# A change to a kernel

A Trainium2 kernel in Tile for eight cores. Each change is traced through the code before it is run; then its result is given, and at the end why.

## The inputs

From the reference program:

~~~python
D_MODEL = 2048
BATCH = 1
SEQ = 256
DEPTH = 2
N_MIXERS = 2
HEAD_DIM = 128
N_QK_HEADS = D_MODEL // HEAD_DIM
N_V_HEADS = 2 * N_QK_HEADS
QK_DIM = N_QK_HEADS * HEAD_DIM
V_DIM = N_V_HEADS * HEAD_DIM
GDN_CONV_DIM = 2 * QK_DIM + V_DIM
GDN_PROJ_DIM = GDN_CONV_DIM + V_DIM + 4 * N_V_HEADS
SHORT_CONV_WIDTH = 5
CHUNK = 64
CONF_WIDTH = 31
FFN_HIDDEN = (8 * D_MODEL + 3 * 256 - 1) // (3 * 256) * 256
N_GDN_LAYERS = (DEPTH + 1) // 2
N_CONF_LAYERS = DEPTH // 2
RMS_EPS = 1e-6
LN_EPS = 1e-5
L2_EPS = 1e-6
kernel_name = "hybrid_gdn_conformer_encoder"
_drawn_inputs = setup_float32
def setup_float32(seed: int = 0) -> dict:
    key = jax.random.key(0)
    ks = iter(jax.random.split(key, 32))
    f32 = jnp.float32
    nrm = lambda shape, s: jax.random.normal(next(ks), shape, f32) * s
    D = D_MODEL
    dt = jnp.exp(jax.random.uniform(next(ks), (N_GDN_LAYERS, 2, N_V_HEADS), f32,
                                    float(np.log(1e-3)), float(np.log(1e-1))))
    return {
        "x": nrm((BATCH, SEQ, D), 1.0),
        "c": nrm((BATCH, D), 1.0),
        "ada_w": nrm((DEPTH, D, 6 * D), 0.5 * D ** -0.5),
        "ada_b": nrm((DEPTH, 6 * D), 0.02),
        "norm_w": 1.0 + nrm((DEPTH, 4, D), 0.1),
        "gdn_in_w": nrm((N_GDN_LAYERS, D, GDN_PROJ_DIM), D ** -0.5),
        "gdn_conv_w": nrm((N_GDN_LAYERS, SHORT_CONV_WIDTH, GDN_CONV_DIM), SHORT_CONV_WIDTH ** -0.5),
        "gdn_A_log": jnp.log(jax.random.uniform(next(ks), (N_GDN_LAYERS, 2, N_V_HEADS), f32, 1.0, 16.0)),
        "gdn_dt_bias": dt + jnp.log(-jnp.expm1(-dt)),
        "gdn_norm_w": 1.0 + nrm((N_GDN_LAYERS, HEAD_DIM), 0.1),
        "gdn_out_w": nrm((N_GDN_LAYERS, V_DIM, D), V_DIM ** -0.5),
        "cf_pw1_w": nrm((N_CONF_LAYERS, D, 2 * D), D ** -0.5),
        "cf_pw1_b": nrm((N_CONF_LAYERS, 2 * D), 0.02),
        "cf_dw_w": nrm((N_CONF_LAYERS, CONF_WIDTH, D), CONF_WIDTH ** -0.5),
        "cf_dw_b": nrm((N_CONF_LAYERS, D), 0.02),
        "cf_ln_w": 1.0 + nrm((N_CONF_LAYERS, D), 0.1),
        "cf_ln_b": nrm((N_CONF_LAYERS, D), 0.02),
        "cf_pw2_w": nrm((N_CONF_LAYERS, D, D), D ** -0.5),
        "cf_pw2_b": nrm((N_CONF_LAYERS, D), 0.02),
        "ffn_in_w": nrm((DEPTH, D, 2 * FFN_HIDDEN), D ** -0.5),
        "ffn_out_w": nrm((DEPTH, FFN_HIDDEN, D), FFN_HIDDEN ** -0.5),
    }
def setup_float32(seed=0):
    import zlib
    import numpy as np
    out = dict(_drawn_inputs(seed))
    spreads = {}
    factors = {'cf_pw1_b': 5.313, 'cf_dw_b': 3.037, 'cf_ln_b': 5.366, 'cf_pw2_b': 3.136}
    for name, (base, spread) in spreads.items():
        noise = np.random.default_rng([zlib.crc32(name.encode()), seed]).standard_normal(out[name].shape)
        drawn = base * np.exp(spread * noise) if base else spread * noise
        out[name] = __import__('jax').numpy.asarray(drawn.astype(out[name].dtype))
    for name, factor in factors.items():
        out[name] = (out[name] * factor).astype(out[name].dtype)
    return out
def setup_inputs():
    return {k: jnp.asarray(v).astype(jnp.bfloat16) for k, v in setup_float32(0).items()}
~~~

## The kernel

This version passes the check below. Parts that the changes do not touch are left out, as marked.

~~~python
import numpy as np
import ml_dtypes
import concourse.bass as bass
from concourse import mybir
BF = mybir.dt.bfloat16
F32 = mybir.dt.float32
ALU = mybir.AluOpType
ACT = mybir.ActivationFunctionType
AX = mybir.AxisListType
GROUPS = [list(range(8))]
RING = 8
def input_shard_spec():
    return {}
def _consts():
    p = np.arange(128)
    d, t = p // 64, p % 64
    c = {}
    same = d[:, None] == d[None, :]
    tj = np.arange(64)
    lv = []
    for s in (1, 2, 4, 8, 16, 32):
        blk = (t[:, None] // (2 * s)) == (tj[None, :] // (2 * s))
# ... lines 23 to 44 left out
    on = [np.repeat((d == k).astype(np.float32)[:, None], 128, 1) for k in range(2)]
    bfs += [tri_incl, tri_strict, on[0], on[1], ms]
    c["bf"] = np.concatenate(bfs, axis=1).astype(ml_dtypes.bfloat16)
    G = ((p[:, None] // 64 == p[None, :] // 64) & (p[:, None] % 16 == p[None, :] % 16)).astype(np.float32) / 2048
# ... lines 49 to 56 left out
def kernel(tc, ins, outs):
    nc = tc.nc
    V, S, P, T = nc.vector, nc.scalar, nc.gpsimd, nc.tensor
# ... lines 60 to 68 left out
    with tc.sbuf_pool(name="cp", bufs=1) as cp, tc.sbuf_pool(name="wp", bufs=RING) as wp, \
# ... lines 70 to 73 left out
        def nosync(later, earlier):
            tc.add_manual_dep(later.ins, earlier.ins.name,
                              mybir.DependencyInfo(mybir.DependencyClass.NoSync, mybir.DependencyReason.DATA), reason="order")
        def pf():
            return psf.tile([128, 512], F32, name="pf", tag="pf")
        def ps(dt=F32):
            return psp.tile([128, 512] if dt == F32 else [128, 1024], dt, name="ps", tag="ps")
        wdmas = []
        def wload(dst, src):
            i = nc.sync.dma_start(out=dst, in_=src)
            tile_dmas[-1].append(i)
            if len(wdmas) >= 8:
                tc.add_manual_dep(i.ins, wdmas[-3].ins.name,
                                  mybir.DependencyInfo(mybir.DependencyClass.Sync, mybir.DependencyReason.DATA),
                                  reason="throttle")
            wdmas.append(i)
        tile_dmas = []
        def gate(first, n, instr):
            for t in range(first + RING, first + RING + n):
                if t < len(tile_dmas):
                    for i in tile_dmas[t]:
                        tc.add_manual_dep(i.ins, instr.ins.name,
                                          mybir.DependencyInfo(mybir.DependencyClass.Sync, mybir.DependencyReason.DATA),
                                          reason="gate")
        def wtile():
            tile_dmas.append([])
            return wp.tile([128, 4224], BF, name="wt", tag="wt")
        def load_cols(w, off, n=256):
            t = wtile()
            v = t[:, 0:16 * n].rearrange("p (k c) -> p k c", k=16)
            src = w[:, bass.ds(off, n)].rearrange("(k p) c -> p k c", p=128)
            for hh in range(2):
                wload(v[:, hh * 8:hh * 8 + 8, :], src[:, hh * 8:hh * 8 + 8, :])
            return v
        def load_rows(w, row0, nk, last=128):
            t = wtile()
            v = t[:, 0:nk * 2048].rearrange("p (k c) -> p k c", k=nk)
            for kk in range(nk):
                r = last if kk == nk - 1 else 128
                wload(v[0:r, kk, :], w[bass.ds(row0 + kk * 128, r), :])
            return v
        warm = cp.tile([128, 512], BF, name="warm")
        warm_set = V.memset(warm[:], 0.0)
        c16 = cp.tile([16, 128], BF, name="c16")
        S.dma_start(out=c16[:], in_=c[0].rearrange("(k p) -> k p", p=128))
        cbf = cp.tile([128, cst["bf"].shape[1]], BF, name="cbf")
        S.dma_start(out=cbf[:, 0:128], in_=cbf_d[:, 0:128])
        rows = cp.tile([128, 128], BF, name="rows")
# ... lines 122 to 124 left out
        ROW_CONV = {}
# ... lines 126 to 130 left out
        dtb = cp.tile([128, 4], BF, name="dtb")
        alg = cp.tile([128, 4], BF, name="alg")
# ... lines 133 to 137 left out
        def load_adarows(i):
            brow[i] = cp.tile([128, 6, 256], BF, name=f"brow{i}", tag="brow", bufs=2)
            nwrow[i] = cp.tile([128, 4, 256], BF, name=f"nwrow{i}", tag="nwrow", bufs=2)
            if i == 0:
                nosync(V.memset(brow[i][:], 0.0), warm_set)
                nosync(V.memset(nwrow[i][:], 0.0), warm_set)
            else:
                P.memset(brow[i][:], 0.0)
                P.memset(nwrow[i][:], 0.0)
            a = S.dma_start(out=brow[i][0:1], in_=ada_b[i:i + 1, :].rearrange("o (v c) -> o v c", v=6)[:, :, bass.ds(pids * 256, 256)])
            b = [S.dma_start(out=nwrow[i][q * 32:q * 32 + 1], in_=norm_w[i:i + 1, :, bass.ds(pids * 256, 256)]) for q in range(4)]
            return [a] + b
        load_adarows(0)
        ROW_DW = []
# ... lines 152 to 156 left out
        ROWV = {}
# ... lines 158 to 163 left out
        late_small.append(S.dma_start(out=rows[r0:r0 + 1, :], in_=ins["gdn_norm_w"][0:1, :]))
# ... lines 165 to 171 left out
        def load_ada(i, v):
            ada_tiles[i, v] = load_cols(ada_w[i], v * 2048 + pid * 256)
# ... lines 174 to 179 left out
        ss0 = cp.tile([128, 4], F32, name="ss0")
        mh2 = cp.tile([128, 2], F32, name="mh2")
        P.memset(mh2[:], -0.5)
        one0 = cp.tile([128, 1], F32, name="one0")
        P.memset(one0[:], 0.0)
        P.memset(one0[0:1], 1.0)
        r0_ = cp.tile([128, 2], F32, name="r0_")
# ... lines 187 to 190 left out
        cond = cp.tile([128, 16], BF, name="cond")
        cond_act = S.activation(cond[:], pst[:, 0:16], ACT.Silu)
        nosync(cond_act, sil0)
        cond32 = cp.tile([128, 16, 32], BF, name="cond32")
        V.tensor_copy(out=cond32[:], in_=cond[:].unsqueeze(2).to_broadcast([128, 16, 32]))
        pwm = psa.tile([128, 512], F32, name="pwm", tag="pa")
# ... lines 197 to 208 left out
        cf = cp.tile([128, cst["f32"].shape[1]], F32, name="cf")
# ... lines 210 to 218 left out
        Gm = cf[:, 0:128]
# ... lines 220 to 251 left out
        KIND = {0: ("B", 1), 1: ("A", 1), 2: ("G", 1), 3: ("B", 2), 4: ("A", 2), 5: ("G", 2)}
        NW = {1: 0, 2: 1, 4: 2, 5: 3}
        def ada_rows(vs, tagn, tiled=True, after=None, dafter=None):
            nr = 128 if tiled else 1
            row = cp.tile([nr, len(vs), 256], BF, name=f"row{tagn}", tag="row")
            for n, (i, v) in enumerate(vs):
                w = ada_tiles[i, v]
                if tiled:
                    pr = psa.tile([128, 512], F32, name="pa", tag="pa") if n == 2 else pf()
                    for kk in range(4):
                        for q in range(4):
                            k = kk * 4 + q
                            mm = T.matmul(pr[q * 32:q * 32 + 32, 0:256], lhsT=cond32[:, k, :], rhs=w[:, k, :],
                                     start=(kk == 0), stop=(kk == 3), tile_position=(0, q * 32))
                            if after is not None:
                                nosync(mm, after)
                else:
                    pr = ps()
                    for k in range(16):
                        T.matmul(pr[0:1, 0:256], lhsT=cond[:, k:k + 1], rhs=w[:, k, :], start=(k == 0), stop=(k == 15))
                if v in NW:
                    t1 = s2.tile([nr, 256], F32, name="t1" if tiled else "t1a", tag="t1")
                    r_ = V.scalar_tensor_tensor(out=t1[:], in0=pr[0:nr, 0:256], scalar=one0[0:nr], in1=brow[i][0:nr, v, :], op0=ALU.add, op1=ALU.add)
                    last_row = V.tensor_tensor(out=row[:, n, :], in0=t1[:], in1=nwrow[i][0:nr, NW[v], :], op=ALU.mult)
                else:
                    r_ = last_row = V.tensor_tensor(out=row[:, n, :], in0=pr[0:nr, 0:256], in1=brow[i][0:nr, v, :], op=ALU.add)
                if dafter is not None and (n >= 2 or not tiled):
                    nosync(r_, dafter)
            return row, last_row
        def ada_gather(rl, tagn):
            row = rl[0]
            tiled = row.shape[0] == 128
            vt = cp.tile([32 if tiled else 8, row.shape[1], 256], BF, name=f"vt{tagn}", tag="vt")
            src = row[::32] if tiled else row[:]
            with tc.collective(replica_groups=GROUPS, shared_outs=[vt[:]], sems=1) as cc:
                inc = cc.remote_dma_broadcast_einops(
                    vt[:].rearrange("r v c -> r (v c)"), src.rearrange("r v c -> r (v c)"),
                    remote_sem=cc.sems[0], repeat="R o f -> S (R o) f")
                cc.wait_inc(cc.sems[0], inc, acquire=[vt[:]])
            return vt
        def ada_bcast(vs, vt, after=None, pe_after=None):
            for n, (i, v) in enumerate(vs):
                pb = psa.tile([128, 512], F32, name="pbm", tag="pa") if n == 2 else pf()
# ... lines 295 to 299 left out
                m = cp.tile([128, 512], BF, name=f"mod{k}{b}", tag=f"mod{k}{b}")
                bc = S.copy(out=m[:], in_=pb[:])
                if after is not None:
                    nosync(bc, after)
                mods[i, k, b] = m
        xres = cp.tile([128, 512], F32, name="xres")
        ssx = [cp.tile([128, 4], F32, name=f"ssx{h}") for h in range(3)]
        P.memset(ssx[2][:], 0.0)
        def x_sumsq():
            for hf in range(2):
                sl = slice(hf * 256, hf * 256 + 256)
                junk = s2.tile([128, 256], F32, name="junk")
                V.scalar_tensor_tensor(out=junk[:], in0=xres[:, sl], scalar=1.0, in1=xres[:, sl], op0=ALU.mult, op1=ALU.mult, accum_out=ssx[hf][:, 3:4])
        last_tr = [None]
        def gather_h(mk, bias):
            hts, pts = [], []
            for hf in range(2):
                pt = ps()
                for jj in range(2):
                    sl = slice(hf * 256 + jj * 128, hf * 256 + jj * 128 + 128)
                    T.matmul(pt[:, jj * 128:jj * 128 + 128], lhsT=bias[:, sl], rhs=ident, start=(jj == 0), stop=False, skip_group_check=True)
                pts.append(pt)
            hs = [s2.tile([128, 8, 128], BF, name="h0a"), s2.tile([128, 8, 128], BF, name="h0b"), s2.tile([128, 8, 256], BF, name="hT1")]
            with tc.collective(replica_groups=GROUPS, shared_outs=[h[:] for h in hs], sems=3) as cc:
                incs = []
                for hf in range(2):
                    pt = pts[hf]
                    for jj in range(2):
                        hb = mk(hf, jj)
                        last_tr[0] = T.matmul(pt[:, jj * 128:jj * 128 + 128], lhsT=hb, rhs=ident, start=False, stop=True, skip_group_check=True)
                        if hf == 0:
                            own = s2.tile([128, 128], BF, name=f"own0{jj}")
                            if jj == 0:
                                S.copy(out=own[:], in_=pt[:, 0:128])
                            else:
                                V.tensor_copy(out=own[:], in_=pt[:, 128:256])
                            incs.append(cc.remote_dma_broadcast_einops(hs[jj][:], own[:], remote_sem=cc.sems[jj], repeat="R p f -> S p R f"))
                    if hf == 1:
                        own = s2.tile([128, 256], BF, name="own1")
                        S.copy(out=own[:], in_=pt[:, 0:256])
                        incs.append(cc.remote_dma_broadcast_einops(hs[2][:], own[:], remote_sem=cc.sems[2], repeat="R p f -> S p R f"))
                for j in range(3):
                    cc.wait_inc(cc.sems[j], incs[j], acquire=[hs[j][:]])
            v = lambda ap: ap.rearrange("c r (a g p) -> c r a g p", a=2, g=4)
            return [[v(hs[0][:]), v(hs[1][:])], [v(hs[2][:, :, 0:128]), v(hs[2][:, :, 128:256])]]
        KS = (0, 2, 4, 6, 1, 3, 5, 7) + tuple(range(8, 16))
        def hmov(hts, k):
            hf, g, j = k // 8, (k % 8) // 2, k % 2
            return hts[hf][j][:, :, :, g, :].rearrange("c r a p -> c a r p")
        mids = []
        def keep_warm(n, after=None):
            p = pf()
            for _ in range(n):
                w = T.matmul(p[:], lhsT=warm[:, 0:128], rhs=warm[:], start=True, stop=True)
                if after is not None:
                    nosync(w, after)
        def boundary(ysend, i, b, nxt=None, extra=None, mid=None, kw=(0, 3), g=None):
            psum = [ps(), ps(), ps()]
            pg = psa.tile([128, 512], F32, name="pg", tag="pa")
            gy = s2.tile([128, 512], F32, name="gy")
            nst = 1 if nxt is None else 4
            T.matmul(pg[:, 0:nst], lhsT=ones_f[0:1, :], rhs=eps4[:, 0:nst], start=True, stop=False)
            pieces = ((0, 0, 256), (1, 0, 128), (1, 128, 128))
            yrs = [(g4p if j == 0 else g2p).tile([128, 8, n], BF, name=f"yr{j}", tag="g4" if j == 0 else "g2") for j, (_, _, n) in enumerate(pieces)]
            with tc.collective(replica_groups=GROUPS, shared_outs=[y[:] for y in yrs], sems=3) as cc:
                incs = [cc.remote_dma_broadcast_einops(
                    yrs[j][:], ysend[j][:].rearrange("t a g c -> t (a g) c"), remote_sem=cc.sems[j],
                    rearrange="R (S p) e c -> S (e p) R c", sizes={"p": 16}) for j in range(3)]
                for j in range(3):
                    cc.wait_inc(cc.sems[j], incs[j], acquire=[yrs[j][:]])
            if kw[0]:
                keep_warm(kw[0])
            for j, (hf, c0, n) in enumerate(pieces):
                o = psum[j][:, 0:n]
                if extra is not None:
                    T.matmul(o, lhsT=sel[hf], rhs=extra[:, c0:c0 + n], start=True, stop=False, skip_group_check=True)
                for rr in range(8):
                    sm = T.matmul(o, lhsT=ident, rhs=yrs[j][:, rr, :], start=(rr == 0 and extra is None), stop=(rr == 7), skip_group_check=True)
                    if j == 2 and rr == 0 and g:
                        gate(*g, sm)
                if j == 0:
                    keep_warm(kw[1], after=sm)
                sl = slice(hf * 256 + c0, hf * 256 + c0 + n)
                junk = s2.tile([128, 256], F32, name="junk2")
                gy_op = V.tensor_tensor(out=gy[:, sl], in0=o, in1=mods[i, "G", b][:, sl], op=ALU.mult)
                nosync(S.activation(junk[:, 0:n], o, ACT.Square, accum_out=ssx[j][:, 0:1]), gy_op)
                if nxt is not None:
                    junk3 = s2.tile([128, 256], F32, name="junk")
                    V.scalar_tensor_tensor(out=junk3[:, 0:n], in0=xres[:, sl], scalar=2.0, in1=gy[:, sl], op0=ALU.mult, op1=ALU.mult, accum_out=ssx[j][:, 1:2])
                    junk4 = s2.tile([128, 256], F32, name="junk4")
                    if j < 2:
                        S.activation(junk4[:, 0:n], gy[:, sl], ACT.Square, accum_out=ssx[j][:, 2:3])
                    else:
                        V.scalar_tensor_tensor(out=junk4[:, 0:n], in0=gy[:, sl], scalar=1.0, in1=gy[:, sl], op0=ALU.mult, op1=ALU.mult, accum_out=ssx[j][:, 2:3])
            for j in range(3):
                last_pg = T.matmul(pg[:, 0:nst], lhsT=Gm, rhs=ssx[j][:, 0:nst], start=False, stop=(j == 2))
                nosync(last_pg, sm)
            if nxt is not None:
                keep_warm(9, after=last_pg)
            mv = s2.tile([128, 4], F32, name="mv")
            V.tensor_copy(out=mv[:, 0:nst], in_=pg[:, 0:nst])
            r1 = s2.tile([128, 1], F32, name="r1")
            P.tensor_tensor(out=r1[:], in0=mv[:, 0:1], in1=mhalf, op=ALU.pow)
            if nxt is None:
                xo = s2.tile([128, 512], BF, name="hb")
# ... lines 405 to 408 left out
            mw = s2.tile([128, 2], F32, name="mw")
            V.scalar_tensor_tensor(out=mw[:, 0:1], in0=mv[:, 2:3], scalar=r1[:], in1=mv[:, 1:2], op0=ALU.mult, op1=ALU.add)
            mw1 = V.scalar_tensor_tensor(out=mw[:, 1:2], in0=mw[:, 0:1], scalar=r1[:], in1=mv[:, 3:4], op0=ALU.mult, op1=ALU.add)
            r2 = s2.tile([128, 1], F32, name="r2")
            P.tensor_tensor(out=r2[:], in0=mw[:, 1:2], in1=mhalf, op=ALU.pow)
            nosync(V.scalar_tensor_tensor(out=xres[:], in0=gy[:], scalar=r1[:], in1=xres[:], op0=ALU.mult, op1=ALU.add), mw1)
            hb = s2.tile([128, 512], BF, name="hb")
            def mk(hf, jj):
                sl = slice(hf * 256 + jj * 128, hf * 256 + jj * 128 + 128)
                V.scalar_tensor_tensor(out=hb[:, sl], in0=xres[:, sl], scalar=r2[:], in1=mods[nxt[0], "A", nxt[1]][:, sl], op0=ALU.mult, op1=ALU.mult)
                return hb[:, sl]
            hts = gather_h(mk, mods[nxt[0], "B", nxt[1]])
            if mid is not None:
                mids.append(mid(last_tr[0]))
            x_sumsq()
            return hts
        def out_proj(lhsTs, wrow, split=False):
            ys = []
            nk = len(lhsTs)
            n = 0
            def mm(p, o0, ncol, k, a, c0, first):
                lt = lhsTs[k]
                T.matmul(p[:, o0:o0 + ncol], lhsT=lt[:, a * 128:a * 128 + 128], rhs=wrow(k)[:, c0:c0 + ncol],
                         start=first, stop=(k == nk - 1), skip_group_check=True)
            def evac(dst, p):
                nonlocal n
                if n % 2 == 0:
                    V.tensor_copy(out=dst, in_=p)
                else:
                    S.copy(out=dst, in_=p)
                n += 1
            y = g4p.tile([128, 2, 4, 256], BF, name="ys0", tag="g4")
            units = [(a, cb) for a in range(2) for cb in range(2)]
            pp = {}
            for kp in ([range(0, nk // 2), range(nk // 2, nk)] if split else [range(nk)]):
                for a, cb in units:
                    if (a, cb) not in pp:
                        pp[a, cb] = ps()
                    for k in kp:
                        for e in range(2):
                            mm(pp[a, cb], e * 256, 256, k, a, cb * 512 + e * 256, k == 0 and e == 0)
                    if kp[-1] == nk - 1:
                        evac(y[:, a, cb * 2:cb * 2 + 2, :].rearrange("t g c -> t (g c)"), pp[a, cb][:])
            ys.append(y)
            for ch in range(2):
                y = g2p.tile([128, 2, 4, 128], BF, name=f"ys{ch + 1}", tag="g2")
                for a in range(2):
                    p = ps()
                    for k in range(nk):
                        for g in range(4):
                            mm(p, g * 128, 128, k, a, 1024 + g * 256 + ch * 128, k == 0 and g == 0)
                    evac(y[:, a].rearrange("t g c -> t (g c)"), p[:])
                ys.append(y)
            return ys
        rl = ada_rows([(0, 1), (0, 0)], "0a", tiled=False, dafter=last_vx)
        tc.add_manual_dep(first_held.ins, rl[1].ins.name,
                          mybir.DependencyInfo(mybir.DependencyClass.Sync, mybir.DependencyReason.DATA), reason="gate")
        vt0 = ada_gather(rl, "0a")
        xTa = [s2.tile([128, 4, 256], BF, name="h0a"), s2.tile([128, 4, 256], BF, name="h0b")]
        xTb = s2.tile([128, 8, 256], BF, name="hT1")
        def xT(k0, n):
            return xTb[:, k0 - 8:k0 - 8 + n] if k0 >= 8 else xTa[k0 // 4][:, k0 % 4:k0 % 4 + n]
# ... lines 471 to 481 left out
        pab = psa.tile([128, 1024], BF, name="pab", tag="pa")
# ... lines 483 to 485 left out
        pwm2 = psa.tile([128, 512], F32, name="pwm2", tag="pa")
        for _ in range(6):
            T.matmul(pwm2[:], lhsT=warm[:, 0:128], rhs=warm[:], start=True, stop=True)
        ab0 = cp.tile([128, 2, 8, 2], F32, name="ab0")
# ... lines 490 to 499 left out
        def hmov0(k):
            return xT(k, 1)[:, 0]
        pv = ps(BF)
        T.transpose(pv[:, 0:128], rows[:], ident)
        chv = cp.tile([128, 128], F32, name="chv")
        V.tensor_copy(out=chv[:], in_=pv[:, 0:128])
        selba = cp.tile([128, 4, 4], F32, name="selba")
        V.tensor_copy(out=selba[:], in_=ident.rearrange("p (t h) -> p t h", t=4)[:, :, bass.ds(pidv * 4, 4)])
        def build_diag(dst, col):
            n = dst.shape[1]
            for i0 in range(0, n, 4):
                m = min(4, n - i0)
                P.tensor_tensor(out=dst[:, i0:i0 + m], in0=ident.unsqueeze(1).to_broadcast([128, m, 128]),
                                in1=chv[:, col + i0:col + i0 + m].unsqueeze(2).to_broadcast([128, m, 128]), op=ALU.mult)
        diag5 = sp.tile([128, 2, 5, 128], BF, name="diag5", tag="diag5")
# ... lines 515 to 517 left out
        for m2 in range(2):
            dv = g4p.tile([128, 2, 5, 128], BF, name=f"diagv{m2}", tag="g4")
# ... lines 520 to 522 left out
        def vec_b(ap, n):
            return ap.unsqueeze(2).to_broadcast([128, n, 64])
        halves = (slice(0, 8), slice(8, 16))
        dirs = (slice(0, 64), slice(64, 128))
        def flat(ap):
            return ap.rearrange("p u j -> p (u j)")
# ... lines 529 to 531 left out
        bfm = g2p.tile([128, 256], F32, name="bfm", tag="g2")
# ... lines 533 to 538 left out
        bav = sp.tile([128, 2, 4, 4], F32, name="bav")
# ... lines 540 to 546 left out
        def le0(*a, **k):
            r = S.activation(*a, **k)
            nosync(r, tab0)
            e0.append(r)
            return r
        nA = sp.tile([128, 4], F32, name="nA")
        le0(nA[:], alg[:], ACT.Exp)
        sx = sp.tile([128, 2, 4, 4], F32, name="sx")
        V.tensor_scalar(out=sx[:, 0], in0=bav[:, 0], scalar1=-1.0, scalar2=None, op0=ALU.mult)
        V.tensor_tensor(out=sx[:, 1], in0=bav[:, 1], in1=dtb[:].unsqueeze(1).to_broadcast([128, 4, 4]), op=ALU.add)
        sxa = sp.tile([128, 2, 4, 4], F32, name="sxa")
# ... lines 558 to 561 left out
        gg = sp.tile([128, 16], F32, name="gg")
        V.scalar_tensor_tensor(out=gg[:].rearrange("p (n h) -> p n h", n=4), in0=sx[:, 1], scalar=-1.0,
                               in1=nA[:].unsqueeze(1).to_broadcast([128, 4, 4]), op0=ALU.mult, op1=ALU.mult)
        beta = sp.tile([128, 16], F32, name="beta")
# ... lines 566 to 569 left out
        raw = g4p.tile([128, 8, 260], BF, name="raw", tag="raw", bufs=1)
        P.memset(raw[:], 0.0)
        ksil = g2p.tile([128, 2, 256], BF, name="ksil", tag="g2")
        qsil = sp.tile([128, 2, 256], BF, name="qsil")
        vrep = sp.tile([128, 4, 4, 2, 64], BF, name="vrep")
        zs = sp.tile([128, 4, 256], BF, name="zs")
        def proj(wt, m, p=None):
            p = pf() if p is None else p
            for k in range(16):
                T.matmul(p[:, 0:256], lhsT=wt[:, k, m * 128:m * 128 + 128], rhs=hmov0(k), start=(k == 0), stop=(k == 15))
            return p
        def conv_one(n, key, wt, m):
            p = proj(wt, m)
            S.copy(out=raw[:, n, 2:258], in_=p[:, 0:256])
            if n in (2, 3):
                acc = s2.tile([128, 256], F32, name=f"dacc{n % 2}")
# ... lines 586 to 591 left out
            pc_ = ps() if n < 2 else psa.tile([128, 512], F32, name="pcv", tag="pa")
# ... lines 593 to 604 left out
        def le(*a, **k):
            r = S.activation(*a, **k)
            nosync(r, tab1)
            le_ops.append(r)
            return r
        ggb = sp.tile([128, 2, 16], BF, name="ggb")
        V.tensor_copy(out=ggb[:, 0], in_=gg[:])
        V.tensor_tensor(out=ggb[:, 1], in0=gg[:], in1=ggb[:, 0], op=ALU.subtract)
        rs_ = [g2p.tile([128, 2, 8, 64], BF, name=f"rs{h}", tag="g2") for h in range(2)]
        dec = g2p.tile([128, 16, 64], BF, name="dec", tag="g2")
        def decay(dst, tri, rh, h):
            p = ps()
            for w in range(2):
                for d in range(2):
                    T.matmul(p[dirs[d], :], lhsT=tri[dirs[d], dirs[d]], rhs=flat(rh[dirs[d], w]), start=(w == 0), stop=(w == 1), skip_group_check=True)
            le(flat(dst[:, halves[h]]), p[:], ACT.Exp)
# ... lines 621 to 623 left out
        sq = g2p.tile([128, 2, 256], BF, name="sq", tag="g2")
        V.tensor_tensor(out=sq[:], in0=ksil[:], in1=ksil[:], op=ALU.mult)
        kr = g2p.tile([128, 2, 4, 2, 64], BF, name="kr", tag="g2")
        rn = g2p.tile([128, 2, 256], BF, name="rn", tag="g2")
        lnt = g2p.tile([128, 512], F32, name="lnt", tag="g2")
# ... lines 629 to 639 left out
        db = g2p.tile([128, 16, 64], BF, name="db", tag="g2")
# ... lines 641 to 645 left out
        ecol = sp.tile([128, 64], F32, name="ecol")
# ... lines 647 to 649 left out
        beg = sp.tile([128, 16], F32, name="beg")
        V.tensor_tensor(out=beg[:], in0=beta[:], in1=eg, op=ALU.mult)
        Lc = g2p.tile([128, 16, 64], BF, name="Lc", tag="g2")
# ... lines 653 to 661 left out
        def mlevel(i, eng):
            M = g2p.tile([128, 16, 64], BF, name="Mlev", tag="mlev", bufs=6)
            for h in halves:
                eng.tensor_tensor(out=M[:, h], in0=Lc[:, h], in1=mlev[i].unsqueeze(1).to_broadcast([128, 8, 64]), op=ALU.mult)
            return M
        identb = eyec.unsqueeze(1).to_broadcast([128, 8, 64])
        Ms = [mlevel(0, V), mlevel(1, V)]
        X = g2p.tile([128, 16, 64], BF, name="Xt", tag="g2")
        Y = g2p.tile([128, 16, 64], BF, name="Yt", tag="g2")
        P1 = g2p.tile([128, 16, 64], BF, name="P1t", tag="g2")
        def bmm(p, A, B, h, acc=False):
            for u in range(8):
                for d in range(2):
                    pr = dirs[d]
                    T.matmul(p[pr, u * 64:u * 64 + 64], lhsT=A[pr, h * 8 + u, :], rhs=B[pr, h * 8 + u, :],
                             start=not acc, stop=True, skip_group_check=acc)
# ... lines 678 to 684 left out
        decT = g2p.tile([128, 16, 64], BF, name="decT", tag="g2")
# ... lines 686 to 692 left out
        egd = g2p.tile([128, 16, 64], BF, name="egd", tag="g2")
        V.tensor_tensor(out=egd[:], in0=vec_b(eg, 16), in1=eyec.unsqueeze(1).to_broadcast([128, 16, 64]), op=ALU.mult)
        ktok = g2p.tile([128, 8, 128], BF, name="ktok", tag="g2")
# ... lines 696 to 701 left out
        def silu_late(op):
            for l in le_ops:
                nosync(op, l)
            return op
        Ms += [mlevel(i, P) for i in range(2, 6)]
        kbg = g4p.tile([128, 16, 128], BF, name="kbg", tag="g4")
        ktl = g4p.tile([128, 16, 128], BF, name="ktl", tag="g4")
# ... lines 709 to 712 left out
        cdI = [g2p.tile([128, 8, 128], BF, name=f"cdI{d}", tag="mlev", bufs=6) for d in range(2)]
# ... lines 714 to 718 left out
        def mY(lev, h):
            p = ps()
            bmm(p, Ms[lev], Y, h)
            S.activation(flat(P1[:, halves[h]]), p[:], ACT.Copy, scale=-1.0)
        def uY(lev, h):
            p = ps()
            bmm(p, X, P1, h)
            return V.tensor_tensor(out=flat(Y[:, halves[h]]), in0=flat(Y[:, halves[h]]), in1=p[:], op=ALU.add)
        def uX(lev, h):
            if lev == 5:
                return
            p2 = ps()
            if h == 0:
                for d in range(2):
                    T.matmul(p2[dirs[d], :], lhsT=ident[dirs[d], dirs[d]], rhs=flat(X[dirs[d], halves[h]]), start=True, stop=False, skip_group_check=True)
            bmm(p2, P1, X, h, acc=(h == 0))
            if h == 0:
                S.copy(out=flat(X[:, halves[h]]), in_=p2[:])
            else:
                V.tensor_tensor(out=flat(X[:, halves[h]]), in0=flat(X[:, halves[h]]), in1=p2[:], op=ALU.add)
# ... lines 739 to 749 left out
        vtok = g4p.tile([128, 16, 128], BF, name="vtok", tag="g4")
# ... lines 751 to 760 left out
        with tc.high_priority():
            wT = g4p.tile([128, 16, 128], BF, name="wT", tag="g4")
            for h in range(2):
                pw_ = [ps(), ps()]
                for u in range(8):
                    for d in range(2):
                        T.matmul(pw_[d][:, u * 64:u * 64 + 64], lhsT=kbg[dirs[d], h * 8 + u], rhs=Y[dirs[d], h * 8 + u], start=True, stop=True)
                for d in range(2):
                    S.activation(wT[:, halves[h], dirs[d]], pw_[d][:].rearrange("p (u j) -> p u j", u=8), ACT.Copy, scale=-1.0)
            vnew = g4p.tile([128, 4, 4, 128], BF, name="vnew", tag="g4")
            Sst = [g4p.tile([128, 4, 4, 128], BF, name=f"Sst{d}", tag="g4") for d in range(2)]
            vps = {}
            def u_mm(s):
                vps[s] = ps()
                for h in range(4):
                    for d in range(2):
                        ch = (s, 3 - s)[d]
                        T.matmul(vps[s][dirs[d], h * 128:h * 128 + 128], lhsT=Y[dirs[d], ch * 4 + h, :],
                                 rhs=vtok[dirs[d], ch * 4 + h], start=(h == 0), stop=(s == 0), skip_group_check=True)
            u_mm(0)
            u_mm(1)
            for s in range(4):
                ch = (s, 3 - s)
                vp = vps[s]
                for hp in range(2):
                    if s > 0:
                        for h in (hp * 2, hp * 2 + 1):
                            for d in range(2):
                                T.matmul(vp[dirs[d], h * 128:h * 128 + 128], lhsT=wT[:, ch[d] * 4 + h, d * 64:d * 64 + 64],
                                         rhs=Sst[d][:, ch[d], h], start=False, stop=True, skip_group_check=True)
                    for d in range(2):
                        pr = dirs[d]
                        dst = vnew[pr, ch[d], hp * 2:hp * 2 + 2].rearrange("p h e -> p (h e)")
                        src_ = vp[pr, hp * 256:hp * 256 + 256]
                        if d == 0:
                            last_vnew = V.tensor_copy(out=dst, in_=src_)
                        else:
                            S.copy(out=dst, in_=src_)
                if s < 3:
                    sps = [ps(), ps()]
                    if s > 0:
                        for hp in range(2):
                            for d in range(2):
                                for h in (hp * 2, hp * 2 + 1):
                                    T.matmul(sps[d][:, h * 128:h * 128 + 128], lhsT=cdI[d][:, (s - 1) * 4 + h], rhs=Sst[d][:, ch[d], h],
                                             start=(h == 0), stop=False, skip_group_check=True)
                    for hp in range(2):
                        for h in (hp * 2, hp * 2 + 1):
                            for d in range(2):
                                T.matmul(sps[d][:, h * 128:h * 128 + 128], lhsT=ktl[dirs[d], ch[d] * 4 + h], rhs=vnew[dirs[d], ch[d], h],
                                         start=(h == 0 and s == 0), stop=True, skip_group_check=True)
                        for d in range(2):
                            nx = ch[d] + (1 if d == 0 else -1)
                            dst = Sst[d][:, nx, hp * 2:hp * 2 + 2].rearrange("p h e -> p (h e)")
                            src_ = sps[d][:, hp * 256:hp * 256 + 256]
                            if d == 1:
                                S.copy(out=dst, in_=src_)
# ... lines 818 to 823 left out
        AT = g2p.tile([128, 16, 64], BF, name="AT", tag="g2")
        p = pf()
        for n in range(4):
            for m in range(2):
# ... lines 828 to 833 left out
        qg = [g2p.tile([128, 16, 64], BF, name=f"qg{d}", tag="g2") for d in range(2)]
        qv = qsil[:].rearrange("p m (n j) -> p n m j", j=64)
        for d in range(2):
            for h in range(2):
                p = pf()
                T.matmul(p[:], lhsT=ones_bf[dirs[d], :], rhs=flat(egd[dirs[d], halves[h]]), start=True, stop=True)
                for m in range(2):
                    V.tensor_tensor(
# ... lines 842 to 844 left out
        sqq = g2p.tile([128, 2, 256], BF, name="sqq", tag="g2")
        V.scalar_tensor_tensor(out=sqq[:], in0=qsil[:], scalar=128 * 128 * 1e-6, in1=qsil[:], op0=ALU.mult, op1=ALU.mult)
        for m in range(4):
            p = proj(gt["z0"] if m < 2 else gt["z1"], m % 2, psa.tile([128, 512], F32, name="pz", tag="pa") if m % 2 == 0 else ps())
            sl_ = silu_late(S.activation(zs[:, m, :], p[:, 0:256], ACT.Silu))
        tab2 = S.preload_act_table_set("natural_log_exp_and_others")
        nosync(tab2, sl_)
        zg = g4p.tile([128, 4, 256], F32, name="zg", tag="g4")
        V.tensor_scalar(out=zg[:], in0=zs[:], scalar1=chv[:, ROWV["gn"]:ROWV["gn"] + 1], scalar2=None, op0=ALU.mult)
        og = g2p.tile([128, 4, 256], BF, name="og", tag="g2")
        for hp in range(2):
            p2 = ps()
            for hh in range(2):
                T.matmul(p2[:, hh * 256:hh * 256 + 256], lhsT=ones_bf, rhs=sqq[:, hp, :], start=(hh == 0), stop=False, skip_group_check=True)
            p = ps()
            for hh in range(2):
                h = hp * 2 + hh
                for n in range(4):
                    u = n * 4 + h
                    o = p[:, hh * 256 + n * 64:hh * 256 + n * 64 + 64]
                    T.matmul(o, lhsT=vnew[:, n, h], rhs=AT[:, u], start=True, stop=False)
                    if n > 0:
                        T.matmul(o, lhsT=Sst[0][:, n, h], rhs=qg[0][:, u], start=False, stop=(n == 3))
                    if n < 3:
                        last_o = T.matmul(o, lhsT=Sst[1][:, n, h], rhs=qg[1][:, u], start=False, stop=True)
            o2 = g2p.tile([128, 512], BF, name=f"o2{hp}", tag="g2")
            sq_o = S.activation(o2[:], p[:], ACT.Square)
            if hp == 0:
                nosync(tab2, sq_o)
            T.matmul(p2[:], lhsT=ones_bf, rhs=o2[:], start=False, stop=True, skip_group_check=True)
            ro = g2p.tile([128, 512], F32, name=f"ro{hp}", tag="g2")
            nosync(S.activation(ro[:], p2[:], ACT.Ln, bias=eps_q, scale=1.0 / 128), tab2)
            last_exp = S.activation(ro[:], ro[:], ACT.Exp, scale=-0.5)
            nosync(last_exp, tab2)
            pz = g2p.tile([128, 512], F32, name=f"pz{hp}", tag="g2")
            V.tensor_tensor(out=pz[:], in0=zg[:, hp * 2:hp * 2 + 2].rearrange("p h t -> p (h t)"), in1=p[:], op=ALU.mult)
            last_og = V.tensor_tensor(out=og[:, hp * 2:hp * 2 + 2].rearrange("p h t -> p (h t)"), in0=ro[:], in1=pz[:], op=ALU.mult)
        vt = ada_gather(ada_rows([(0, 2), (0, 4), (0, 3), (0, 5)], "0b", after=last_o, dafter=last_og), "0b")
        xq = cp.tile([128, 512], BF, name="xq")
# ... lines 884 to 888 left out
        nosync(V.tensor_copy(out=xres[:], in_=xq[:]), last_vnew)
        x_sumsq()
        ys = out_proj([og[:, h, :] for h in range(4)], lambda k: go[k // 2][:, k % 2, :], split=True)
        nosync(S.preload_act_table_set("silu_and_others"), last_exp)
        ada_bcast([(0, 2), (0, 4), (0, 3), (0, 5)], vt, last_vnew)
        for e in load_adarows(1):
            nosync(e, last_silu)
        def load_ffn(i):
            w = ins["ffn_in_w"][i]
            wr = w.rearrange("(k p) (t c) -> p k t c", p=128, t=2)
            tiles = {}
            for k0 in range(0, 16, 3):
                nk = min(3, 16 - k0)
                t = wtile()
                v = t[:, 0:nk * 1408].rearrange("p (k t c) -> p k t c", k=nk, t=2)
                for kk in range(nk):
                    wload(v[:, kk], wr[:, KS[k0 + kk], :, bass.ds(pid * 704, 704)])
                    tiles[KS[k0 + kk]] = v[:, kk]
            return tiles
# ... lines 908 to 921 left out
        def ffn(i, wi, wo, hts, g=None):
            accs = [ps() for _ in range(4)] + [pf() for _ in range(2)]
            def col(b, t):
                return 640 if b == 5 else b * 128 + t * 768
# ... lines 926 to 935 left out
            hid = g4p.tile([128, 6, 256], BF, name="hid", tag="g4")
            lo, hi = slice(0, 64), slice(64, 128)
            def act(c, dst, b, src):
                S.activation(sgs[c % 3][dst, :], accs[b][src, 0:256], ACT.Silu)
            sgs = [s2.tile([128, 256], F32, name=f"sg{c}") for c in range(3)]
# ... lines 941 to 958 left out
        ys = ffn(0, wi0, wo0, hts, (go_at, 2))
# ... lines 960 to 964 left out
        pb2 = cp.tile([8, 256], BF, name="pb2")
        S.dma_start(out=pb2[:], in_=ins["cf_pw2_b"][0].rearrange("(r c) -> r c", r=8))
# ... lines 967 to 974 left out
        ND = (9, 6)
        for m in range(2):
            for t0 in range(ND[m], 31, 8):
                nt = min(8, 31 - t0)
                dt = g2p.tile([128, 8, 128], BF, name=f"ddw{m}{t0}", tag="mlev" if t0 < 28 else "g2", bufs=6 if t0 < 28 else None)
# ... lines 980 to 984 left out
        hb_g = sp.tile([128, 2], F32, name="hb_g")
        V.tensor_scalar(out=hb_g[:], in0=chv[:, ROWV["pg"]:ROWV["pg"] + 2], scalar1=0.5, scalar2=None, op0=ALU.mult)
        up = sp.tile([128, 2, 286], BF, name="up")
        P.memset(up[:], 0.0)
        accs_ = []
        for m in range(2):
# ... lines 991 to 997 left out
            th = s2.tile([128, 256], F32, name="th")
# ... lines 999 to 1002 left out
            acc = s2.tile([128, 256], F32, name=f"dacc{m}")
# ... lines 1004 to 1009 left out
        u1 = g2p.tile([128, 2, 2, 256], BF, name="u1", tag="g2")
# ... lines 1011 to 1020 left out
        strow = g2p.tile([1, 512], F32, name="strow", tag="g2")
        V.tensor_copy(out=strow[:], in_=pst_[0:1, :])
        stall = g2p.tile([8, 512], F32, name="stall", tag="g2")
        with tc.collective(replica_groups=GROUPS, shared_outs=[stall[:]], sems=1) as cc:
            inc = cc.remote_dma_broadcast_einops(stall[:], strow[:], remote_sem=cc.sems[0], repeat="R o f -> S (R o) f")
            cc.wait_inc(cc.sems[0], inc, acquire=[stall[:]])
        ada_bcast([(1, 2), (1, 4), (1, 3)], vt, pe_after=last_st)
        keep_warm(3, after=last_st)
# ... lines 1029 to 1031 left out
        keep_warm(14, after=lpb)
        mu = g2p.tile([128, 256], F32, name="mu", tag="g2")
        V.tensor_scalar(out=mu[:], in0=pbs[0][:, 0:256], scalar1=1.0 / 2048, scalar2=None, op0=ALU.mult)
        m2 = g2p.tile([128, 256], F32, name="m2", tag="g2")
# ... lines 1036 to 1042 left out
        un = g2p.tile([128, 2, 256], BF, name="un", tag="g2")
        for m in range(2):
            tt = s2.tile([128, 256], F32, name=f"tt{m}")
# ... lines 1046 to 1049 left out
        ys = out_proj([un[:, m, :] for m in range(2)], lambda k: w2[:, k, :])
        hts = boundary(ys, 1, 1, (1, 2), extra=pb2, kw=(3, 1), mid=lambda m: ada_rows([(1, 5)], "1c", after=m))
        vt = ada_gather(mids.pop(), "1c")
        ys = ffn(1, wi1, wo1, hts, (w2_at, 1))
# ... lines 1054 to 1056 left out
        fin = [g4p.tile([128, 8, 256], BF, name=f"fin{hf}", tag="g4") for hf in range(2)]
        with tc.collective(replica_groups=GROUPS, shared_outs=[f[:] for f in fin], sems=2) as cc:
            incs = [cc.remote_dma_broadcast_einops(fin[hf][:], xo[:, hf * 256:hf * 256 + 256], remote_sem=cc.sems[hf],
                                                   repeat="R p f -> S p R f") for hf in range(2)]
            for hf in range(2):
                cc.wait_inc(cc.sems[hf], incs[hf], acquire=[fin[hf][:]])
        for hf in range(2):
            for a in range(2):
# ... lines 1065 to 1068 left out
~~~

## The check

Each version is built for the chip and then run in the instruction-level simulator with its race detector on. The run must end, and the outputs must be finite and agree with the reference within bounds. A version can fail by a data race, a semaphore race, a deadlock, NaN or inf, wrong values, a read of memory that it has not written, or a refusal by the build. The simulator fills memory that was never written with NaN and refuses most reads of bytes that still belong to an earlier tile. Tile gives a tile its slot at its first write; tiles of one tag take their slots in the order in which the code first writes them, while other ready work may be reordered; a deadlock over slots is found when the kernel is built.

## Change 1, to the kernel above

~~~diff
--- before.py
+++ after.py
@@ -800,10 +800,12 @@
                     sps = [ps(), ps()]
                     if s > 0:
                         for hp in range(2):
-                            for d in range(2):
-                                for h in (hp * 2, hp * 2 + 1):
-                                    T.matmul(sps[d][:, h * 128:h * 128 + 128], lhsT=cdI[d][:, (s - 1) * 4 + h], rhs=Sst[d][:, ch[d], h],
-                                             start=(h == 0), stop=False, skip_group_check=True)
+                            for h in (hp * 2, hp * 2 + 1):
+                                for r in range(2):
+                                    for d in range(2):
+                                        rr = dirs[r if d == 0 else 1 - r]
+                                        T.matmul(sps[d][:, h * 128:h * 128 + 128], lhsT=cdI[d][rr, (s - 1) * 4 + h], rhs=Sst[d][rr, ch[d], h],
+                                                 start=(h == 0 and r == 0), stop=False, skip_group_check=True)
                     for hp in range(2):
                         for h in (hp * 2, hp * 2 + 1):
                             for d in range(2):
@@ -869,8 +871,6 @@
                         last_o = T.matmul(o, lhsT=Sst[1][:, n, h], rhs=qg[1][:, u], start=False, stop=True)
             o2 = g2p.tile([128, 512], BF, name=f"o2{hp}", tag="g2")
             sq_o = S.activation(o2[:], p[:], ACT.Square)
-            if hp == 0:
-                nosync(tab2, sq_o)
             T.matmul(p2[:], lhsT=ones_bf, rhs=o2[:], start=False, stop=True, skip_group_check=True)
             ro = g2p.tile([128, 512], F32, name=f"ro{hp}", tag="g2")
             nosync(S.activation(ro[:], p2[:], ACT.Ln, bias=eps_q, scale=1.0 / 128), tab2)
~~~

### Trace

1. Hunks in order.
- Hunk 1, in `for s in range(4)` under `if s < 3` and `if s > 0`: each K=128 matmul of `cdI[d]` by `Sst[d]` becomes two K=64 matmuls over `rr = dirs[r if d == 0 else 1 - r]`. Loop order is now h, r, d. The start flag becomes `start=(h == 0 and r == 0)`. It touches the banks of `sps[0]` and `sps[1]` and reads of `cdI` and `Sst`. No tag, shape or semaphore changes.
- Hunk 2 removes `nosync(tab2, sq_o)` for hp=0, an ordering edge on ScalarE. No buffer changes.

2. Unrolled issue order at s=1, hp=0.
- h=0: A = sps[0], rows 0-63, start; B = sps[1], rows 64-127, start; C = sps[0], rows 64-127; D = sps[1], rows 0-63.
- h=1 repeats this with start False, on columns 128-255.
- hp=1 repeats it for h=2,3. The last group is h=3 on columns 384-511.
- s=2 repeats the whole, with cdI index `(s - 1) * 4 + h` = 4..7. At s=0 and s=3 the block does not run.

3. Are the sums right? Rows 0-63 plus rows 64-127 cover the old contraction once for each d. For d=1 the order is rows 64-127, then rows 0-63, which is still complete. Operands start at partition 0 or 64, both legal, and lhsT and rhs use the same `rr`. The output is 128 partitions by 128 fp32 in one bank. The values are closed by `rr` taking both halves over r=0,1.

4. Do the start flags lose a partial sum? Each bank gets exactly one start, at h=0 and r=0, its first matmul. That clears the whole bank's bits. For h=1, the first half finds clear bits and overwrites, and the second half finds set bits and adds. The ktl matmuls use `start=(h == 0 and s == 0)`, False for s>0, so they add. This closes in program order.

5. Are the inputs written? `Sst[d][:, ch[d], h]` is read in halves of the partitions that the old code read whole, for the same ch and h. The same tile accesses carry the dependency on the evacuations. `cdI[d]` likewise keeps its 128 partitions and 8 columns. No new bytes are read.

6. Can two row tiles write one bank at once? A and C both write all 128 partitions of sps[0], columns 0-127, A from array rows 0-63 and C from rows 64-127. B and D do the same to sps[1]. The Trainium skill's PSUM page says different row tiles may not access one PSUM bank at the same time and that software must synchronise them; writes from different row tiles of one tiling mode into one bank × quadrant raise PSUM_COLLISION. What orders A before C? No semaphore and no evacuation stands between them, and both are TensorE instructions in one queue. Tile gives two TensorE instructions queue order only, which does not suffice across row tiles; each row tile needs its own PSUM tile.

7. Does the interleaving save it? B stands between A and C and uses C's rows, so C can only follow B through them. The Trainium skill's TensorE page says matmuls start and complete in program order, so with equal N=128, A should finish by the time B does. This makes a physical overlap unlikely, yet it is an argument from timing: A and C share neither rows nor a wait. A detector that asks for an ordering between row tiles would report the pair.

8. Does the remaining code already mix row tiles in a bank? `u_mm` and `bmm` use rows `dirs[d]` with outputs on partitions `dirs[d]`, so their quadrants are disjoint. The `pw_[d]` matmuls and the ktl matmuls at s=0 keep one row half to one bank. The old K=128 cdI matmuls shared rows with every other tile. So the mix is new. It also reaches the ktl group: sps[0] last took rows 64-127 from cdI, and then ktl writes it from rows 0-63, again across row tiles.

9. Hunk 2: can a Square run under a wrong table? Without the edge, tab2 may precede the hp=0 Square. `nosync(tab2, sl_)` still puts tab2 after a Silu of zs, and Ln and Exp keep their edges to tab2. The hp=1 Square never had an edge placing tab2 after it, so Square under the log-exp set was already allowed. The skill also says that the back end puts a table load before any activation that needs one. No data edge was removed, since NoSync carried only order.

10. Forecast: values, flags, operands and table order hold. The riskiest access is C's accumulation into A's bank from the other row half, repeated for every h at s=1 and s=2, held only by queue order and the spacing that B provides. A PSUM bank conflict between row tiles is the likeliest report; a pass remains possible if in-order completion counts as ordering.

Verdict before the run: it fails with a data race (chance of passing: 36 in 100).

### Result

The version failed with a data race.

~~~text
concourse.bass_interp.WorkerRaceCondition: Worker process crashed during simulation: 1 (exit code 1), 2 (exit code 1), 3 (exit code 1), 4 (exit code 1), 5 (exit code 1), 6 (exit code 1), 7 (exit code 1), 8 (exit code 1)
Worker 1 raised bass_rust.PsumBankConflict: PSUM bank conflict (core 0): PE WRITE(ps_1439) and the earlier PE WRITE(ps_1439) both use PSUM bank 1, partitions 0-31, and nothing orders them: the earlier instruction is PE instruction #1794 and engine PE is only synchronized with PE instructions through #1770. PSUM collision: two Tensor Engine matmuls from different row tiles (stationary operands at SBUF partitions 0 and 64, tiling mode 64x128) write the same PSUM bank quadrant (partitions 0-127 and 0-127) without ordering. The PE array runs different row tiles of one tiling mode concurrently; on  [cut]
Prior Instruction I-1441 :  PE Matmult out=[dt.float32@ps_1439_set:[[512, 128], [1, 128]]] in=[dt.bfloat16@Sst0_1380_set+512:[[2048, 64], [1, 128]], dt.bfloat16@cdI0_692_set:[[1024, 64], [1, 128]]] start_tensor_calc=True stop_tensor_calc=False tile_size=(64, 128) tile_position=(0, 0) ldweights=False  layer=timed_kernel
Current Instruction I-1443 :  PE Matmult out=[dt.float32@ps_1439_set:[[512, 128], [1, 128]]] in=[dt.bfloat16@Sst0_1380_set+131584:[[2048, 64], [1, 128]], dt.bfloat16@cdI0_692_set+65536:[[1024, 64], [1, 128]]] start_tensor_calc=False stop_tensor_calc=False tile_size=(64, 128) tile_position=(64, 0) ldweights=False  layer=timed_kernel
Prior Instruction Traceback:
File "kernel.py", line 807, in kernel
T.matmul(sps[d][:, h * 128:h * 128 + 128], lhsT=cdI[d][rr, (s - 1) * 4 + h], rhs=Sst[d][rr, ch[d], h],
~~~

## Trying a fix

Step 6 found this fault: I-1441 is its A and I-1443 its C, both writing all partitions of `ps_1439` from row tiles 0 and 64 in mode 64x128, with PE ordered only through #1770. The repair can keep row tiles of one mode in disjoint quadrants; `cdI` is likely diagonal, so 64x64 blocks suffice.

~~~diff
--- before.py
+++ after.py
@@ -805,6 +805,6 @@
                                     for d in range(2):
                                         rr = dirs[r if d == 0 else 1 - r]
-                                        T.matmul(sps[d][:, h * 128:h * 128 + 128], lhsT=cdI[d][rr, (s - 1) * 4 + h], rhs=Sst[d][rr, ch[d], h],
-                                                 start=(h == 0 and r == 0), stop=False, skip_group_check=True)
+                                        T.matmul(sps[d][rr, h * 128:h * 128 + 128], lhsT=cdI[d][rr, (s - 1) * 4 + h, rr], rhs=Sst[d][rr, ch[d], h],
+                                                 start=(h == 0), stop=False, skip_group_check=True)
                     for hp in range(2):
                         for h in (hp * 2, hp * 2 + 1):
~~~

Each half now writes only the partitions `rr`, so the two row tiles share a bank but no quadrant, and `start=(h == 0)` clears each pair of quadrants once. Two risks remain. `cdI` is built in left-out lines; an off-diagonal part would give wrong values. The `ktl` matmuls still write quadrants last written from the other row tile, but in mode 64x128 after 64x64, and the reported collision concerns one mode. No slot is added. Chance of passing: 80 in 100.

The patched version passed the check.

The run confirms that the two row halves may share a bank when each writes only its own partitions `rr`; it was not run on a chip. The patch cures the fault and keeps the split and the interleave, giving up the products outside the two diagonal blocks. That `cdI` is zero there was guessed from left-out lines; correct values support it. The removed `nosync(tab2, sq_o)` passed too, but was not tested alone.

## Why change 1 failed

The deciding rule is in the message and in the Trainium skill's PSUM page: matmuls from different row tiles of one tiling mode may not write one bank and quadrant together, and software must order them. Before the change each `cdI` matmul used all 128 rows, so no two row halves of one tiling mode added into `sps[d]`.

The skill page measures such collisions on trn2 as error 1004 or silently wrong sums, so the hazard is real. Whether this spacing, with another matmul on rows 64-127 in between, would overlap on a chip was not run.

The trace in hindsight. The forecast was right, by the right cause, which step 6 found. Its clause that each row tile needs its own PSUM tile is stricter than the rule: row tiles on disjoint quadrants may share a bank, as step 8 notes of `u_mm` and the patched version shows. Step 2's order agrees with the message, with room for B between A and C.

Step 7 weakened the finding with the interleaving; the result settles that program order and spacing do not count as ordering for the detector between different row tiles of one tiling mode that write one bank and quadrant.

Step 8's second pair, cdI rows 64-127 followed by ktl rows 0-63 in `sps[0]`, was not reported in the failing run, which stopped earlier. In the patched version that pair is still there on partitions 64-127, now as a 64x64 tile followed by a 64x128 one, and the check passes it. The run does not show whether the change of tiling mode or something else clears it, and it says nothing of the same pair with both in mode 64x128.

Step 9 held as far as the run shows: the patched version keeps the second hunk and passes.

To carry over. When a change splits a matmul's contraction into row halves, check whether both halves write the same PSUM bank and quadrant with only TensorE queue order between them; an interleaved matmul to another bank does not order them for the detector.
